# A change to a kernel

A Trainium2 kernel in raw Bass. Each change is traced through the code before it is run; then its result is given, and at the end why.

## The inputs

From the reference program:

~~~python
D_MODEL = 1024
BATCH = 1
SEQ = 1024
DEPTH = 1
HEAD_DIM = 64
SWA_Q_HEADS = 8
SWA_KV_HEADS = 2
SWA_WINDOW = 128
DIL_HEADS = 4
DIL_PAIRS = ((128, 1), (512, 4), (2048, 16))
MEM_HEADS = 4
MEM_LEN = 256
BLOCK = 128
ROPE_THETA = 10000.0
LN_EPS = 1e-5
RMS_EPS = 1e-6
DEEPNORM_ALPHA = (2 * DEPTH) ** 0.25
DEEPNORM_BETA = (8 * DEPTH) ** -0.25
W_A = SWA_Q_HEADS * HEAD_DIM
W_KV_A = SWA_KV_HEADS * HEAD_DIM
W_B = DIL_HEADS * HEAD_DIM
W_C = MEM_HEADS * HEAD_DIM
D_MIX = W_A + W_B + W_C
IN_SPLITS = (W_A, W_KV_A, W_KV_A, W_B, W_B, W_B, W_C, D_MIX)
D_IN = sum(IN_SPLITS)
kernel_name = "hymba_swa_sink_dilated_mem_deepnorm"
_drawn_inputs = setup_inputs
def setup_inputs(seed: int = 0) -> dict:
    key = jax.random.key(seed)
    ks = jax.random.split(key, 10)
    x = jax.random.normal(ks[0], (BATCH, SEQ, D_MODEL), jnp.float32)
    mem = jax.random.normal(ks[1], (BATCH, MEM_LEN, D_MODEL), jnp.float32)
    w_in = jax.random.normal(ks[2], (DEPTH, D_MODEL, D_IN), jnp.float32) * D_MODEL ** -0.5
    b_in = 0.02 * jax.random.normal(ks[3], (DEPTH, D_IN), jnp.float32)
    w_mem = jax.random.normal(ks[4], (DEPTH, D_MODEL, 2 * W_C), jnp.float32) * D_MODEL ** -0.5
    attn_sinks = 0.5 * jax.random.normal(ks[5], (DEPTH, SWA_Q_HEADS), jnp.float32)
    g_branch = 1.0 + 0.05 * jax.random.normal(ks[6], (DEPTH, D_MIX), jnp.float32)
    w_out = (jax.random.normal(ks[7], (DEPTH, D_MIX, D_MODEL), jnp.float32)
             * D_MIX ** -0.5 * DEEPNORM_BETA)
    ln_gain = 1.0 + 0.05 * jax.random.normal(ks[8], (DEPTH, D_MODEL), jnp.float32)
    ln_bias = 0.02 * jax.random.normal(ks[9], (DEPTH, D_MODEL), jnp.float32)
    return {"x": x, "mem": mem, "w_in": w_in, "b_in": b_in, "w_mem": w_mem,
            "attn_sinks": attn_sinks, "g_branch": g_branch, "w_out": w_out,
            "ln_gain": ln_gain, "ln_bias": ln_bias}
def setup_inputs(seed=0):
    import zlib
    import numpy as np
    out = dict(_drawn_inputs(seed))
    spreads = {}
    factors = {'attn_sinks': 8.0, 'g_branch': 3.866, 'ln_bias': 2.858}
    for name, (base, spread) in spreads.items():
        noise = np.random.default_rng([zlib.crc32(name.encode()), seed]).standard_normal(out[name].shape)
        drawn = base * np.exp(spread * noise) if base else spread * noise
        out[name] = __import__('jax').numpy.asarray(drawn.astype(out[name].dtype))
    for name, factor in factors.items():
        out[name] = (out[name] * factor).astype(out[name].dtype)
    return out
~~~

## The kernel

This version passes the check below. Parts that the changes do not touch are left out, as marked.

~~~python
from contextlib import ExitStack
import numpy as np
import concourse.bass as bass
from concourse import mybir
F32 = mybir.dt.float32
F32R = mybir.dt.float32r
ALU = mybir.AluOpType
ACT = mybir.ActivationFunctionType
AX = mybir.AxisListType
P = 128
SEQ = 1024
DM = 1024
MEM = 256
NB = SEQ // P
NBM = MEM // P
KT = DM // P
HD = 64
HA, GA = 8, 2
# ... lines 19 to 22 left out
DEPTH = 1
ALPHA = float((2 * DEPTH) ** 0.25)
# ... lines 25 to 28 left out
C = 256
HALF = 512
W_A, W_KV, W_B, W_C = HA * HD, GA * HD, HB * HD, HC * HD
# ... lines 32 to 37 left out
FT = (W_A + W_B + W_C) // P
# ... lines 39 to 43 left out
def units():
# ... lines 45 to 48 left out
        b = [("b", i, j, 1, i + 1) for j in range(HB)]
        c = [("c", i, 2 * j, 2, NBM) for j in range(HC // 2)]
        out += [a[0], b[0], a[1], b[1], a[2], b[2], a[3], b[3], c[0], c[1]]
# ... lines 52 to 66 stand in the diff
        return [(0, C * (heads - 1) + nk * P)]
    return [(c, min(c + HALF, nk * P)) for c in range(0, nk * P, HALF)]
def prob_tiles(u):
    kind, i, _, heads, nk = UNITS[u]
    if kind == "b":
        return [(0, t, t * P) for t in range(nk)]
    first = i + 1 - nk if kind == "a" else 0
    return [(hh, first + t, hh * C + t * P) for hh in range(heads) for t in range(nk)]
class Plan:
    def __init__(self):
# ... lines 77 to 81 left out
        self.key_jobs = [n for n, (c, _) in enumerate(self.jobs)
                         if self.chunks[c][0] in ("mk", "kva", "kb")]
        self.steps = [("rows", 0), ("rows", 1), ("rows", 2)]
        for n in range(len(self.jobs)):
# ... lines 86 to 88 left out
            if n - 1 in self.key_jobs:
                self.steps.append(("keys", self.key_jobs.index(n - 1)))
        wide, narrow = [], []
        for what, n in self.steps:
            if what == "rows":
# ... lines 94 to 100 stand in the diff
            if v < len(UNITS):
                narrow.append(("q", v))
            if 0 <= v - 1 < len(UNITS):
                wide += [("scores", v - 1, c) for c in range(len(key_chunks(v - 1)))]
            if 0 <= v - 2 < len(UNITS):
                for c in range(-(-len(prob_tiles(v - 2)) // 4)):
# ... lines 107 to 118 stand in the diff
          ident_d, rope_d, mask_a_d, mask_b_d, out):
    plan = Plan()
    jobs, kinds = plan.jobs, plan.chunks
    n_jobs, n_units = len(jobs), len(UNITS)
    with ExitStack() as ctx:
        def sem(name):
# ... lines 125 to 150 stand in the diff
        top = -(-nc.sbuf_base // 32) * 32
        def at(name, shape, dt, offset):
            return nc.alloc_sbuf_tensor_at(name, shape, dt, offset=offset)
        class Region:
            def __init__(self, size):
# ... lines 156 to 162 left out
        x_hi = at("x_hi", [P, KT, SEQ], F32R, r_x.base)
        x_lo = at("x_lo", [P, KT, SEQ], F32R, lo_half)
        wo_hi = at("wo_hi", [P, FT, DM], F32R, r_x.base)
        wo_raw = at("wo_raw", [P, FT, DM], F32, lo_half)
# ... lines 167 to 180 left out
        zt = at("zt", [P, FT, SEQ], F32, r_z.base)
# ... lines 182 to 187 left out
        gate = [r_s.base + s * 2 * nbytes(KT, P) for s in range(2)]
        g_hi = [at(f"g_hi{s}", [P, KT, P], F32R, o) for s, o in enumerate(gate)]
        g_raw = [at(f"g_raw{s}", [P, KT, P], F32, o + nbytes(KT, P)) for s, o in enumerate(gate)]
        g_lo = [at(f"g_lo{s}", [P, KT, P], F32R, o + nbytes(KT, P)) for s, o in enumerate(gate)]
        gain = at("gain", [P, DM], F32, r_s.base)
        bias = at("bias", [P, DM], F32, r_s.base + nbytes(DM))
        res = [at(f"res{s}", [P, DM], F32, r_s.base + (2 + s) * nbytes(DM)) for s in range(2)]
# ... lines 195 to 209 left out
        gate_e = [at(f"gate_e{s}", [P, HALF], F32, Region(nbytes(HALF)).base) for s in range(2)]
# ... lines 211 to 217 left out
        z_bias, neg_z_bias = small("z_bias", FT), small("neg_z_bias", FT)
# ... lines 219 to 226 left out
        square_out = at("square_out", [P, DM], mybir.dt.bfloat16, Region(2 * DM).base)
        stats, moments = small("stats", 2, 2, 6), small("moments", 2, 2)
        ln_log, ln_rstd, ln_shift = small("ln_log", 2), small("ln_rstd", 2), small("ln_shift", 2)
# ... lines 230 to 237 stand in the diff
            n = turns[key]
            return n, ring[n % len(ring)]
        def slot_of(c):
            return (c + 2) % 3
        def heads_view(ap, n):
            return ap.rearrange("p (h d) -> p h d", h=n)
# ... lines 244 to 247 left out
        def v_tile(u, t, hh):
            kind, _, h0, _, _ = UNITS[u]
# ... lines 250 to 254 left out
        def q_cols(u, hh):
            kind, _, h0, _, _ = UNITS[u]
# ... lines 257 to 268 left out
        block = ctx.enter_context(nc.Block())
        @block.sync
        def _(sp):
            def load_rows(r):
                if r >= 2:
                    sp.wait_ge(narrow_full, plan.narrow["rows", r - 2, 1] + 1)
                src = mem[0, r * P:(r + 1) * P, :] if r < NBM else \
                    x[0, (r - NBM) * P:(r - NBM + 1) * P, :]
                sp.dma_start(rows[r % 2][:, :], src).then_inc(rows_in[r % 2], 16)
            def load_chunk(c):
                if c >= 3:
                    sp.wait_ge(wide_full, plan.wide["job", plan.last_job[c - 3]] + 1)
                _, of_mem, col, _ = kinds[c]
                src = (w_mem if of_mem else w_in)[0, :, col:col + C]
                src = src.rearrange("(k p) n -> p k n", p=P)
                for h in range(2):
                    k = slice(h * KT // 2, (h + 1) * KT // 2)
                    sp.dma_start(w_raw[slot_of(c)][:, k, :], src[:, k, :])\
                      .then_inc(chunk_in[slot_of(c)][h], 16)
            def load_gate(f):
# ... lines 289 to 295 stand in the diff
            load_rows(0)
            sp.dma_start(ident[:, :], ident_d).then_inc(ident_in, 16)
            load_chunk(0)
# ... lines 299 to 303 left out
            sp.dma_start(b_row[:, :], b_in[0, 0:QKV].partition_broadcast(P)).then_inc(bias_in, 16)
            load_rows(4)
            sp.dma_start(rope[:, :, :], rope_d.rearrange("(b p) d -> p b d", p=P)).then_inc(rope_in, 16)
# ... lines 307 to 311 left out
            with nc.allow_non_contiguous_dma(reason="one value per partition"):
                sp.dma_start(z_bias[:, :], b_in[0, COL_Z:].rearrange("(f p) -> p f", p=P))\
                  .then_inc(gate_cols_in, 16)
                sp.dma_start(g_col[:, :], g_branch[0].rearrange("(f p) -> p f", p=P))\
                  .then_inc(gate_cols_in, 16)
            sp.dma_start(sink_row[:, :], sinks[0].partition_broadcast(P)).then_inc(sinks_in, 16)
            sp.dma_start(mask_a[:, :], mask_a_d).then_inc(masks_in, 16)
            sp.dma_start(mask_b[:, :], mask_b_d).then_inc(masks_in, 16)
            for c in range(4, len(kinds)):
# ... lines 321 to 328 stand in the diff
                if i >= 2:
                    sp.wait_ge(stored[i % 2], 16 * (i // 2))
                sp.dma_start(res[i % 2][:, :], x[0, i * P:(i + 1) * P, :]).then_inc(res_in[i % 2], 16)
            load_residual(0)
            load_residual(1)
            for i in range(NB):
                sp.wait_ge(finished, i + 1)
                sp.dma_start(out[0, i * P:(i + 1) * P, :], res[i % 2][:, :]).then_inc(stored[i % 2], 16)
                if i + 2 < NB:
                    load_residual(i + 2)
            for s in range(2):
# ... lines 340 to 352 stand in the diff
                    n, bank = bank_of(narrow, plan.narrow, ("rows", r, h))
                    if n >= 2:
                        pe.wait_ge(narrow_read[n % 2], n // 2)
# ... lines 356 to 359 left out
            def project(n):
# ... lines 361 to 363 left out
                pe.wait_ge(narrow_read[split % 2], split // 2 + 1)
                _, bank = bank_of(wide, plan.wide, ("job", n))
# ... lines 366 to 368 left out
                cols = slice(i * P, (i + 1) * P)
                for h in range(2):
                    pe.wait_ge(chunk_rounded, 2 * c + h + 1)
                    pe.wait_ge(chunk_split, 2 * c + h + 1)
                    for k in range(h * KT // 2, (h + 1) * KT // 2):
                        dst = bank[:, 0:C]
                        pe.matmul(dst, t_hi[:, k, cols], w_hi[s][:, k, :], start=(k == 0), stop=False)
                        pe.matmul(dst, t_hi[:, k, cols], w_lo[s][:, k, :], start=False, stop=False)
                        mm = pe.matmul(dst, t_lo[:, k, cols], w_hi[s][:, k, :], start=False, stop=(k == KT - 1))
                mm.then_inc(wide_full, 1)
            def transpose_keys(k):
                _, heads = key_dst(k)
                if k < NBM:
                    pe.wait_ge(h_read, plan.key_jobs[k] + 1)
# ... lines 383 to 385 left out
                if n >= 2:
                    pe.wait_ge(narrow_read[n % 2], n // 2)
                for h in range(heads):
                    twice = keys2[k % 2][:, h, :, :].rearrange("p a d -> p (a d)")
                    t = pe.transpose(bank[:, h * P:(h + 1) * P], twice, ident[:, :])
                t.then_inc(narrow_full, 1)
# ... lines 392 to 411 stand in the diff
                if n >= 2:
                    pe.wait_ge(narrow_read[n % 2], n // 2)
                pe.wait_ge(q_twice, u + 1)
                for hh in range(heads):
                    twice = q2[u % 2][:, hh, :, :].rearrange("p a d -> p (a d)")
                    t = pe.transpose(bank[:, hh * P:(hh + 1) * P], twice, ident[:, :])
                t.then_inc(narrow_full, 1)
            def score(u):
# ... lines 420 to 432 stand in the diff
                            dst = bank[:, hh * C:hh * C + nk * P]
                            keys = k_a[:, h // (HA // GA), (i + 1 - nk) * P:(i + 1) * P]
                        elif kind == "b":
                            dst, keys = bank[:, 0:hi - lo], k_b[:, h, lo:hi]
                        else:
                            dst, keys = bank[:, hh * C:(hh + 1) * C], k_c[:, h, :]
                        pe.matmul(dst, q_hi[u % 2][:, hh * P:(hh + 1) * P], keys, start=True, stop=False)
                        mm = pe.matmul(dst, q_lo[u % 2][:, hh * P:(hh + 1) * P], keys, start=False, stop=True)
                    mm.then_inc(wide_full, 1)
            def transpose_probs(u):
                pe.wait_ge(probs_ready, u + 1)
                tiles = prob_tiles(u)
                for c, _ in plan.pt_chunks(u):
                    n, bank = bank_of(narrow, plan.narrow, ("probs", u, c))
                    if n >= 2:
                        pe.wait_ge(narrow_read[n % 2], n // 2)
                    for j, (_, _, col) in enumerate(tiles[4 * c:4 * c + 4]):
                        t = pe.transpose(bank[:, j * P:(j + 1) * P], prob[u % 2][:, col:col + P], ident[:, :])
                    t.then_inc(narrow_full, 1)
            def times_v(u):
                heads = UNITS[u][3]
# ... lines 454 to 467 stand in the diff
            def transpose_y(i):
                pe.wait_ge(o_scaled, i + 1)
                for h in range(2):
                    n, bank = bank_of(narrow, plan.narrow, ("y", i, h))
                    if n >= 2:
                        pe.wait_ge(narrow_read[n % 2], n // 2)
                    for j in range(4):
# ... lines 475 to 514 stand in the diff
            def chunk_hi(c):
                s = slot_of(c)
                for h in range(2):
                    act.wait_ge(chunk_in[s][h], 16 * (c // 3 + 1))
                    k = slice(h * KT // 2, (h + 1) * KT // 2)
                    act.activation(w_hi[s][:, k, :], w_raw[s][:, k, :], ACT.Copy).then_inc(chunk_rounded, 1)
            def rows_hi(r):
                for h in range(2):
                    act.wait_ge(narrow_full, plan.narrow["rows", r, h] + 1)
                    _, bank = bank_of(narrow, plan.narrow, ("rows", r, h))
                    dst, i = (mem_hi, r) if r < NBM else (x_hi, r - NBM)
# ... lines 526 to 528 left out
            def keys_hi(k):
                dst, heads = key_dst(k)
                act.wait_ge(narrow_full, plan.narrow["keys", k] + 1)
                _, bank = bank_of(narrow, plan.narrow, ("keys", k))
                act.activation(dst, bank[:, 0:heads * P].rearrange("p (h t) -> p h t", h=heads), ACT.Copy)\
                   .then_inc(keys_rounded, 1)
            def gate_hi(f):
                act.wait_ge(gate_in[f % 2], 16 * (f // 2 + 1))
                act.activation(g_hi[f % 2][:, :, :], g_raw[f % 2][:, :, :], ACT.Copy).then_inc(gate_rounded, 1)
# ... lines 538 to 541 left out
            for what, n in plan.steps:
# ... lines 543 to 546 left out
                else:
                    for c, job in split_at.items():
                        if job == n:
                            chunk_hi(c)
                    if n == n_jobs - 4:
# ... lines 552 to 569 stand in the diff
                _, bank = bank_of(narrow, plan.narrow, ("q", u))
                if u >= 2:
                    act.wait_ge(wide_full, scores_turn(u - 2) + 1)
                act.activation(q_hi[u % 2][:, 0:heads * P], bank[:, 0:heads * P], ACT.Copy, scale=SCALE)\
                   .then_inc(q_rounded, 1)
            def unit_exp(u):
                kind, _, _, heads, nk = UNITS[u]
                s, r = u % 2, u % 4
                act.wait_ge(neg_max, u + 1)
                if kind == "c":
                    _, bank = bank_of(wide, plan.wide, ("scores", u, 0))
                    if u >= 2:
                        act.wait_ge(narrow_full, probs_turn(u - 2) + 1)
                if u >= 4:
                    act.wait_ge(o_done, u - 3)
                for hh in range(heads):
                    cols = slice(hh * C, hh * C + nk * P)
                    src = bank[:, cols] if kind == "c" else prob[s][:, cols]
                    e = act.activation(prob[s][:, cols], src, ACT.Exp, bias=nb[:, r, hh:hh + 1],
                                       accum_out=den[:, r, hh:hh + 1])
                e.then_inc(probs_ready, 1)
                if kind == "a":
                    act.wait_ge(sink_gap_ready, a_index[u] + 1)
                    act.activation(gap_exp[:, r, :], gap[:, r, :], ACT.Exp).then_inc(sink_exp_ready, 1)
            def unit_pt(u):
                for c, w in plan.pt_chunks(u):
                    if w % 2 == 0:
                        act.wait_ge(narrow_full, plan.narrow["probs", u, c] + 1)
                        n, bank = bank_of(narrow, plan.narrow, ("probs", u, c))
                        if w >= 4:
                            act.wait_ge(pv_done, plan.pt_unit[w - 4] + 1)
                        size = P * len(prob_tiles(u)[4 * c:4 * c + 4])
                        act.activation(prob_t[w % 4][:, 0:size], bank[:, 0:size], ACT.Copy).then_inc(narrow_read[n % 2], 1)
            def block_rms(i):
                act.wait_ge(o_done, UB * (i + 1))
                for j, (lo, n) in enumerate(((0, W_A), (W_A, W_B), (W_A + W_B, W_C))):
                    sqr = act.activation(square_out[:, lo:lo + n], qo[:, i, lo:lo + n], ACT.Square, scale=float(n) ** -0.5,
                                         accum_out=sq[:, i % 2, j:j + 1])
                sqr.then_inc(squares, 1)
                act.wait_ge(squares, i + 1)
# ... lines 610 to 638 stand in the diff
                    act.activation(ln_log[:, s:s + 1], moments[:, s, 1:2], ACT.Ln, bias=LN_EPS).then_inc(ln_logged, 1)
# ... lines 640 to 646 stand in the diff
                    act.activation(res[s][:, :], res[s][:, :], ACT.Identity, bias=ln_shift[:, s:s + 1],
                                   scale=ln_rstd[:, s:s + 1]).then_inc(normed, 1)
        @block.vector
        def _(dve):
            def rows_lo(r):
                for h in range(2):
# ... lines 653 to 655 left out
                    ks, cols = slice(4 * h, 4 * h + 4), slice(i * P, (i + 1) * P)
                    dve.tensor_tensor(lo[:, ks, cols], bank[:, :].rearrange("p (k t) -> p k t", k=4),
                                      f32(hi[:, ks, cols]), ALU.subtract).then_inc(narrow_read[n % 2], 1)
            def keys_lo(k):
                dst, heads = key_dst(k)
# ... lines 661 to 665 left out
            def finish_job(n):
# ... lines 667 to 690 left out
                if kind in ("kva", "kb", "q"):
# ... lines 692 to 701 left out
                    half = HD // 2
# ... lines 703 to 707 left out
                    if k is not None:
                        shape = [P, nh, 2, HD]
                        dve.tensor_tensor(keys2[k % 2][:, 0:nh, :, :], r3.unsqueeze(2).to_broadcast(shape),
                                          s3.unsqueeze(2).to_broadcast(shape), ALU.add).then_inc(keys_rotated, 1)
# ... lines 712 to 714 left out
            for what, n in plan.steps:
                {"rows": rows_lo, "job": finish_job, "keys": keys_lo}[what](n)
            dve.wait_ge(gate_cols_in, 32)
# ... lines 718 to 734 stand in the diff
                n, bank = bank_of(narrow, plan.narrow, ("q", u))
                if u >= 2:
                    dve.wait_ge(wide_full, scores_turn(u - 2) + 1)
                dve.scalar_tensor_tensor(q_lo[u % 2][:, 0:heads * P], bank[:, 0:heads * P], SCALE,
                                         f32(q_hi[u % 2][:, 0:heads * P]), ALU.mult, ALU.subtract)\
                   .then_inc(narrow_read[n % 2], 1)
            def unit_max(u):
                kind, i, h0, heads, nk = UNITS[u]
# ... lines 743 to 745 left out
                if kind == "c":
                    dve.wait_ge(wide_full, plan.wide["scores", u, 0] + 1)
                    _, bank = bank_of(wide, plan.wide, ("scores", u, 0))
# ... lines 749 to 753 left out
                for c, (lo, hi) in enumerate(key_chunks(u)):
                    dve.wait_ge(wide_full, plan.wide["scores", u, c] + 1)
                    _, bank = bank_of(wide, plan.wide, ("scores", u, c))
# ... lines 757 to 778 left out
            def unit_pt(u):
                for c, w in plan.pt_chunks(u):
                    if w % 2 == 1:
                        dve.wait_ge(narrow_full, plan.narrow["probs", u, c] + 1)
                        n, bank = bank_of(narrow, plan.narrow, ("probs", u, c))
                        if w >= 4:
                            dve.wait_ge(pv_done, plan.pt_unit[w - 4] + 1)
                        size = P * len(prob_tiles(u)[4 * c:4 * c + 4])
                        dve.tensor_copy(prob_t[w % 4][:, 0:size], bank[:, 0:size]).then_inc(narrow_read[n % 2], 1)
            def unit_out(u):
                kind, i, _, heads, _ = UNITS[u]
                r = u % 4
                dve.wait_ge(probs_ready, u + 1)
                total = den
                if kind == "a":
                    dve.wait_ge(sink_exp_ready, a_index[u] + 1)
                    dve.tensor_tensor(den_all[:, r, :], den[:, r, :], gap_exp[:, r, :], ALU.add)\
                       .then_inc(den_sum, 1)
                    dve.wait_ge(den_sum, a_index[u] + 1)
                    total = den_all
                dve.reciprocal(rden[:, r, 0:heads], total[:, r, 0:heads]).then_inc(den_rcp, 1)
                dve.wait_ge(den_rcp, u + 1)
# ... lines 801 to 841 stand in the diff
                        n, bank = bank_of(narrow, plan.narrow, ("y", i, h))
# ... lines 843 to 849 stand in the diff
                    for h in range(2):
                        bs = dve.bn_stats(stats[:, s, h, :], res[s][:, h * HALF:(h + 1) * HALF])
# ... lines 852 to 858 stand in the diff
                    dve.scalar_tensor_tensor(ln_shift[:, s:s + 1], moments[:, s, 0:1], -1.0, ln_rstd[:, s:s + 1],
                                             ALU.mult, ALU.mult).then_inc(ln_shift_ready, 1)
        @block.gpsimd
        def _(pool):
            for c in range(len(kinds)):
                s = slot_of(c)
                for h in range(2):
                    pool.wait_ge(chunk_rounded, 2 * c + h + 1)
# ... lines 867 to 876 stand in the diff
                    pool.wait_ge(narrow_full, plan.narrow["q", u - 2] + 1)
                q = heads_view(qo[:, i, q_cols(u, 0):q_cols(u, 0) + heads * HD], heads)
                pool.tensor_copy(q2[u % 2][:, 0:heads, :, :], q.unsqueeze(2).to_broadcast([P, heads, 2, HD]))\
                    .then_inc(q_twice, 1)
            pool.wait_ge(q_rotated, 3 * NB)
            pool.wait_ge(h_read, n_jobs)
            unit_q_twice(0)
# ... lines 884 to 896 stand in the diff
                        pool.wait_ge(ln_in, 32)
                    pool.wait_ge(normed, i + 1)
                    pool.tensor_tensor(res[s][:, :], res[s][:, :], gain[:, :], ALU.mult).then_inc(gained, 1)
                    pool.wait_ge(gained, i + 1)
                    pool.tensor_tensor(res[s][:, :], res[s][:, :], bias[:, :], ALU.add).then_inc(finished, 1)
# ... lines 902 to 930 left out
~~~

## The check

Each version is built for the chip and then run in the instruction-level simulator with its race detector on. The run must end, and the outputs must be finite and agree with the reference within bounds. A version can fail by a data race, a semaphore race, a deadlock, NaN or inf, wrong values, a read of memory that it has not written, or a refusal by the build. The simulator fills memory that was never written with NaN and refuses most reads of bytes that still belong to an earlier tile.

## Change 1, to the kernel above

~~~diff
--- before.py
+++ after.py
@@ -52,15 +52,28 @@
     return out
 UNITS = units()
 UB = len(UNITS) // NB
-AT_RMS, AT_SCALE, AT_Y, AT_YSPLIT, AT_OUT = UB + 3, UB + 4, UB + 5, UB + 6, UB + 7
-AT_RES0, AT_RES1 = AT_OUT + 5, AT_OUT + 10
-AT_STATS, AT_NORM = AT_OUT + 11, AT_OUT + 12
-ITERATIONS = UB * (NB - 1) + AT_NORM + 1
-WO_FIRST = 5
-PIECES = 10
-def block_at(v, at):
-    i, r = divmod(v - at, UB)
-    return i if r == 0 and 0 <= i < NB else None
+GATE_ITERATIONS = 2
+GATES = 2 * FT
+WO_FIRST = GATE_ITERATIONS * GATES + 2
+WO_TILES = 2
+OUT_ITERATIONS = [6] * (NB - 3) + [9, 6, 1]
+OUT_AT = [WO_FIRST + FT // WO_TILES]
+for block in range(1, NB):
+    OUT_AT.append(max(OUT_AT[-1] + OUT_ITERATIONS[block - 1], UB * (block + 1) + 8))
+RMS_AT = [v - 4 for v in OUT_AT]
+SCALE_AT = [v - 3 for v in OUT_AT]
+Y_AT = [v - 2 for v in OUT_AT]
+YSPLIT_AT = [v - 1 for v in OUT_AT]
+RES_AT = [[v + -(-n // 2) for v, n in zip(OUT_AT, OUT_ITERATIONS)],
+          [v + n for v, n in zip(OUT_AT, OUT_ITERATIONS)]]
+STATS_AT = RES_AT[1]
+NORM_AT = [v + 1 for v in STATS_AT]
+ITERATIONS = NORM_AT[-1] + 1
+def block_at(v, stage_at):
+    return stage_at.index(v) if v in stage_at else None
+def wo_tiles(v):
+    first = (v - WO_FIRST) * WO_TILES
+    return list(range(first, first + WO_TILES)) if 0 <= first < FT else []
 def key_chunks(u):
     kind, _, _, heads, nk = UNITS[u]
     if kind != "b":
@@ -94,7 +107,6 @@
                 narrow += [("rows", n, h) for h in range(2)]
             else:
                 (narrow if what == "keys" else wide).append((what, n))
-        wide += [("gate", n) for n in range(2 * FT)]
         self.pt_unit = []
         self.pt = {}
         for v in range(ITERATIONS):
@@ -107,12 +119,12 @@
                     self.pt[v - 2, c] = len(self.pt_unit)
                     self.pt_unit.append(v - 2)
                     narrow.append(("probs", v - 2, c))
-            if block_at(v, AT_Y) is not None:
-                narrow += [("y", block_at(v, AT_Y), h) for h in range(2)]
+            if block_at(v, Y_AT) is not None:
+                narrow += [("y", block_at(v, Y_AT), h) for h in range(2)]
         self.wide = {key: n for n, key in enumerate(wide)}
         self.narrow = {key: n for n, key in enumerate(narrow)}
         for n, key in enumerate(wide):
-            assert key[0] != "scores" or wide[n - 3][0] == "gate" or wide[n - 3][1] <= key[1] - 2
+            assert key[0] != "scores" or wide[n - 3][0] == "job" or wide[n - 3][1] <= key[1] - 2
     def pt_chunks(self, u):
         return [(c, self.pt[u, c]) for c in range(-(-len(prob_tiles(u)) // 4))]
 def layer(nc, x, mem, w_in, b_in, w_mem, sinks, g_branch, w_out, ln_gain, ln_bias,
@@ -125,26 +137,27 @@
             return ctx.enter_context(nc.semaphore(name))
         ident_in, bias_in, rope_in = sem("ident_in"), sem("bias_in"), sem("rope_in")
         gate_cols_in, sinks_in, masks_in = sem("gate_cols_in"), sem("sinks_in"), sem("masks_in")
-        wo_in, ln_in = sem("wo_in"), sem("ln_in")
+        wo_in, ln_in = [sem(f"wo_in{k}") for k in range(FT)], sem("ln_in")
         rows_in = [sem(f"rows_in{s}") for s in range(2)]
         chunk_in = [[sem(f"chunk_in{s}{h}") for h in range(2)] for s in range(3)]
         gate_in = [sem(f"gate_in{s}") for s in range(2)]
         res_in = [sem(f"res_in{s}") for s in range(2)]
         stored = [sem(f"stored{s}") for s in range(2)]
         wide_full, narrow_full = sem("wide_full"), sem("narrow_full")
+        gate_full, out_full = sem("gate_full"), sem("out_full")
         narrow_read = [sem(f"narrow_read{b}") for b in range(2)]
         rows_rounded, chunk_rounded, chunk_split = sem("rows_rounded"), sem("chunk_rounded"), sem("chunk_split")
         gate_rounded, gate_split, h_read = sem("gate_rounded"), sem("gate_split"), sem("h_read")
         rope_parts, keys_rotated, q_rotated = sem("rope_parts"), sem("keys_rotated"), sem("q_rotated")
         keys_rounded, negated, gate_exp = sem("keys_rounded"), sem("negated"), sem("gate_exp")
-        gate_plus_one, gate_inverted, gate_done = sem("gate_plus_one"), sem("gate_inverted"), sem("gate_done")
+        gate_logged, gate_sigmoid, gate_done = sem("gate_logged"), sem("gate_sigmoid"), sem("gate_done")
         q_twice, q_rounded, row_max = sem("q_twice"), sem("q_rounded"), sem("row_max")
         neg_max, sink_gap_ready, sink_exp_ready = sem("neg_max"), sem("sink_gap_ready"), sem("sink_exp_ready")
         probs_ready, pv_done, den_sum = sem("probs_ready"), sem("pv_done"), sem("den_sum")
         den_rcp, o_done = sem("den_rcp"), sem("o_done")
         squares, rms_logged, rms_ready = sem("squares"), sem("rms_logged"), sem("rms_ready")
         o_scaled, y_rounded, y_split = sem("o_scaled"), sem("y_rounded"), sem("y_split")
-        wo_rounded, wo_split, out_full = sem("wo_rounded"), sem("wo_split"), sem("out_full")
+        wo_rounded, wo_split = sem("wo_rounded"), sem("wo_split")
         res_sum, ln_part, ln_stats = sem("res_sum"), sem("ln_part"), sem("ln_stats")
         ln_logged, ln_rstd_ready, ln_shift_ready = sem("ln_logged"), sem("ln_rstd_ready"), sem("ln_shift_ready")
         normed, gained, finished = sem("normed"), sem("gained"), sem("finished")
@@ -230,8 +243,8 @@
         assert top <= nc.sbuf_usable_end, top
         wide = [ctx.enter_context(nc.psum_tensor(f"wide{b}", [P, HALF], F32)) for b in range(3)]
         narrow = [ctx.enter_context(nc.psum_tensor(f"narrow{b}", [P, HALF], F32)) for b in range(2)]
-        o_ps = [ctx.enter_context(nc.psum_tensor(f"o_ps{b}", [P, HALF], F32)) for b in range(2)]
-        out_ps = ctx.enter_context(nc.psum_tensor("out_ps", [P, HALF], F32))
+        long_ps = [ctx.enter_context(nc.psum_tensor(f"long_ps{b}", [P, HALF], F32)) for b in range(2)]
+        o_ps = ctx.enter_context(nc.psum_tensor("o_ps", [P, HALF], F32))
         def f32(ap):
             return ap.bitcast(F32)
         def bank_of(ring, turns, key):
@@ -289,7 +302,7 @@
                 if f < 2:
                     sp.wait_ge(wide_full, plan.wide["job", plan.last_job[6]] + 1)
                 else:
-                    sp.wait_ge(wide_full, plan.wide["gate", 2 * (f - 2) + 1] + 1)
+                    sp.wait_ge(gate_full, 2 * (f - 2) + 2)
                 src = w_in[0, :, COL_Z + f * P:COL_Z + (f + 1) * P]
                 sp.dma_start(g_raw[f % 2][:, :, :], src.rearrange("(k p) n -> p k n", p=P))\
                   .then_inc(gate_in[f % 2], 16)
@@ -321,8 +334,9 @@
                 load_chunk(c)
             for f in range(FT):
                 load_gate(f)
-            sp.wait_ge(wide_full, plan.wide["gate", 2 * FT - 1] + 1)
-            sp.dma_start(wo_raw[:, :, :], w_out[0].rearrange("(k p) n -> p k n", p=P)).then_inc(wo_in, 16)
+            sp.wait_ge(gate_full, GATES)
+            for k in range(FT):
+                sp.dma_start(wo_raw[:, k, :], w_out[0, k * P:(k + 1) * P, :]).then_inc(wo_in[k], 16)
             sp.dma_start(gain[:, :], ln_gain[0].partition_broadcast(P)).then_inc(ln_in, 16)
             sp.dma_start(bias[:, :], ln_bias[0].partition_broadcast(P)).then_inc(ln_in, 16)
             def load_residual(i):
@@ -340,13 +354,6 @@
                 sp.wait_ge(stored[s], 16 * (NB // 2))
         @block.tensor
         def _(pe):
-            def three_passes(dst, pairs):
-                last = len(pairs) - 1
-                for n, (s_hi, s_lo, m_hi, m_lo) in enumerate(pairs):
-                    pe.matmul(dst, s_hi, m_hi, start=(n == 0), stop=False)
-                    pe.matmul(dst, s_hi, m_lo, start=False, stop=False)
-                    mm = pe.matmul(dst, s_lo, m_hi, start=False, stop=(n == last))
-                return mm
             def transpose_rows(r):
                 pe.wait_ge(rows_in[r % 2], 16 * (r // 2 + 1))
                 for h in range(2):
@@ -392,20 +399,24 @@
             pe.wait_ge(ident_in, 16)
             for what, n in plan.steps:
                 {"rows": transpose_rows, "job": project, "keys": transpose_keys}[what](n)
-            for f in range(FT):
-                pe.wait_ge(gate_rounded, f + 1)
-                pe.wait_ge(gate_split, f + 1)
-                for h in range(2):
-                    n = 2 * f + h
-                    _, bank = bank_of(wide, plan.wide, ("gate", n))
-                    if n < 3:
-                        pe.wait_ge(h_read, n_jobs + n - 2)
-                    else:
-                        pe.wait_ge(gate_done, n - 2)
-                    cols = slice(h * HALF, (h + 1) * HALF)
-                    three_passes(bank[:, :], [(g_hi[f % 2][:, k, :], g_lo[f % 2][:, k, :], x_hi[:, k, cols],
-                                               x_lo[:, k, cols]) for k in range(KT)])\
-                        .then_inc(wide_full, 1)
+            def gate_products(v, part):
+                n, step = divmod(v, GATE_ITERATIONS)
+                f, h = divmod(n, 2)
+                shares = 2 * GATE_ITERATIONS
+                share = 2 * step + part
+                if share == 0:
+                    pe.wait_ge(gate_rounded, f + 1)
+                    pe.wait_ge(gate_split, f + 1)
+                    if n >= 2:
+                        pe.wait_ge(gate_done, n - 1)
+                cols = slice(h * HALF, (h + 1) * HALF)
+                dst = long_ps[n % 2][:, :]
+                for k in range(share * KT // shares, (share + 1) * KT // shares):
+                    pe.matmul(dst, g_hi[f % 2][:, k, :], x_hi[:, k, cols], start=(k == 0), stop=False)
+                    pe.matmul(dst, g_hi[f % 2][:, k, :], x_lo[:, k, cols], start=False, stop=False)
+                    mm = pe.matmul(dst, g_lo[f % 2][:, k, :], x_hi[:, k, cols], start=False, stop=(k == KT - 1))
+                if share == shares - 1:
+                    mm.then_inc(gate_full, 1)
             def transpose_q(u):
                 heads = UNITS[u][3]
                 n, bank = bank_of(narrow, plan.narrow, ("q", u))
@@ -420,13 +431,14 @@
                 kind, i, h0, heads, nk = UNITS[u]
                 split = plan.narrow["q", u]
                 pe.wait_ge(narrow_read[split % 2], split // 2 + 1)
+                if u == 0:
+                    pe.wait_ge(h_read, n_jobs)
+                    last = plan.narrow["keys", len(plan.key_jobs) - 1]
+                    pe.wait_ge(narrow_read[last % 2], last // 2 + 1)
                 if u >= 2:
                     pe.wait_ge(probs_ready, u - 1)
                 for c, (lo, hi) in enumerate(key_chunks(u)):
-                    n, bank = bank_of(wide, plan.wide, ("scores", u, c))
-                    since = n - plan.wide["scores", 0, 0]
-                    if since < 3:
-                        pe.wait_ge(gate_done, 2 * FT + since - 2)
+                    _, bank = bank_of(wide, plan.wide, ("scores", u, c))
                     for hh in range(heads):
                         h = h0 + hh
                         if kind == "a":
@@ -454,14 +466,14 @@
                 for c, _ in plan.pt_chunks(u):
                     n = plan.narrow["probs", u, c]
                     pe.wait_ge(narrow_read[n % 2], n // 2 + 1)
-                if u >= 2:
-                    pe.wait_ge(o_done, u - 1)
+                if u >= 1:
+                    pe.wait_ge(o_done, u)
                 tiles = prob_tiles(u)
                 for hh in range(heads):
                     mine = [(n, t) for n, (h, t, _) in enumerate(tiles) if h == hh]
                     for n, t in mine:
                         w = plan.pt[u, n // 4] % 4
-                        mm = pe.matmul(o_ps[u % 2][:, hh * HD:(hh + 1) * HD],
+                        mm = pe.matmul(o_ps[:, hh * HD:(hh + 1) * HD],
                                        prob_t[w][:, (n % 4) * P:(n % 4 + 1) * P], v_tile(u, t, hh),
                                        start=(n == mine[0][0]), stop=(n == mine[-1][0]))
                 mm.then_inc(pv_done, 1)
@@ -475,40 +487,44 @@
                         f = 4 * h + j
                         t = pe.transpose(bank[:, j * P:(j + 1) * P], qo[:, i, f * P:(f + 1) * P], ident[:, :])
                     t.then_inc(narrow_full, 1)
-            def project_out(i, piece):
-                half, p = divmod(piece, PIECES // 2)
+            def out_products(i, share, shares):
                 passes = [(y_hi[:, i, k, :], wo_hi, k) for k in range(FT)] + \
                          [(y_hi[:, i, k, :], wo_lo, k) for k in range(FT)] + \
                          [(y_lo[:, k, i * P:(i + 1) * P], wo_hi, k) for k in range(FT)]
-                if p == 0:
-                    pe.wait_ge(y_split, i + 1)
-                    pe.wait_ge(wo_split, FT)
-                    if 2 * i + half:
-                        pe.wait_ge(res_sum, 2 * i + half)
-                size = -(-len(passes) // (PIECES // 2))
-                for n in range(p * size, min((p + 1) * size, len(passes))):
-                    y, w, k = passes[n]
-                    mm = pe.matmul(out_ps[:, :], y, w[:, k, half * HALF:(half + 1) * HALF],
-                                   start=(n == 0), stop=(n == len(passes) - 1))
-                if p == PIECES // 2 - 1:
-                    mm.then_inc(out_full, 1)
-            pe.wait_ge(h_read, n_jobs)
-            last = plan.narrow["keys", len(plan.key_jobs) - 1]
-            pe.wait_ge(narrow_read[last % 2], last // 2 + 1)
+                total = 2 * len(passes)
+                for n in range(share * total // shares, (share + 1) * total // shares):
+                    half, p = divmod(n, len(passes))
+                    if n == 0:
+                        pe.wait_ge(y_split, i + 1)
+                        pe.wait_ge(wo_split, FT)
+                    if p == 0 and i == 0:
+                        pe.wait_ge(gate_done, GATES - 1 + half)
+                    if p == 0 and i > 0:
+                        pe.wait_ge(res_sum, 2 * i + half - 1)
+                    y, w, k = passes[p]
+                    mm = pe.matmul(long_ps[half][:, :], y, w[:, k, half * HALF:(half + 1) * HALF],
+                                   start=(p == 0), stop=(p == len(passes) - 1))
+                    if p == len(passes) - 1:
+                        mm.then_inc(out_full, 1)
+            def filler(v, part):
+                if v < GATE_ITERATIONS * GATES:
+                    gate_products(v, part)
+                for i in range(NB):
+                    if OUT_AT[i] <= v < OUT_AT[i] + OUT_ITERATIONS[i]:
+                        out_products(i, 2 * (v - OUT_AT[i]) + part, 2 * OUT_ITERATIONS[i])
             for v in range(ITERATIONS):
+                if 0 <= v - 1 < n_units:
+                    score(v - 1)
+                filler(v, 0)
                 if v < n_units:
                     transpose_q(v)
-                if 0 <= v - 1 < n_units:
-                    score(v - 1)
                 if 0 <= v - 2 < n_units:
                     transpose_probs(v - 2)
+                filler(v, 1)
                 if 0 <= v - 3 < n_units:
                     times_v(v - 3)
-                if block_at(v, AT_Y) is not None:
-                    transpose_y(block_at(v, AT_Y))
-                for p in range(PIECES):
-                    if block_at(v, AT_OUT + p) is not None:
-                        project_out(block_at(v, AT_OUT + p), p)
+                if block_at(v, Y_AT) is not None:
+                    transpose_y(block_at(v, Y_AT))
         @block.scalar
         def _(act):
             nc.scalar.preload_act_table_set("natural_log_exp_and_others")
@@ -552,18 +568,17 @@
                         gate_hi(0)
                     if n == n_jobs - 3:
                         gate_hi(1)
-            act.wait_ge(negated, 2)
-            for f in range(FT):
-                for h in range(2):
-                    n = 2 * f + h
-                    act.wait_ge(wide_full, plan.wide["gate", n] + 1)
-                    _, bank = bank_of(wide, plan.wide, ("gate", n))
-                    if n >= 2:
-                        act.wait_ge(gate_done, n - 1)
-                    act.activation(gate_e[n % 2][:, :], bank[:, :], ACT.Exp, bias=neg_z_bias[:, f:f + 1], scale=-1.0)\
-                       .then_inc(gate_exp, 1)
-                if f + 2 < FT:
-                    gate_hi(f + 2)
+            def half_sigmoid(n):
+                e = gate_e[n % 2][:, :]
+                if n >= 2:
+                    act.wait_ge(gate_done, n - 1)
+                act.wait_ge(gate_full, n + 1)
+                act.activation(e, long_ps[n % 2][:, :], ACT.Exp, bias=neg_z_bias[:, n // 2:n // 2 + 1], scale=-1.0)\
+                   .then_inc(gate_exp, 1)
+                act.wait_ge(gate_exp, n + 1)
+                act.activation(e, e, ACT.Ln, bias=1.0).then_inc(gate_logged, 1)
+                act.wait_ge(gate_logged, n + 1)
+                act.activation(e, e, ACT.Exp, scale=-1.0).then_inc(gate_sigmoid, 1)
             def unit_q_hi(u):
                 heads = UNITS[u][3]
                 act.wait_ge(narrow_full, plan.narrow["q", u] + 1)
@@ -610,29 +625,33 @@
                 act.activation(rms_log[:, i % 2, :], sq[:, i % 2, :], ACT.Ln, bias=RMS_EPS).then_inc(rms_logged, 1)
                 act.wait_ge(rms_logged, i + 1)
                 act.activation(rms[:, i % 2, :], rms_log[:, i % 2, :], ACT.Exp, scale=-0.5).then_inc(rms_ready, 1)
+            act.wait_ge(negated, 2)
             for v in range(ITERATIONS):
+                if 0 <= v - 1 < n_units:
+                    unit_exp(v - 1)
                 if v < n_units:
                     unit_q_hi(v)
-                if 0 <= v - 1 < n_units:
-                    unit_exp(v - 1)
                 if 0 <= v - 2 < n_units:
                     unit_pt(v - 2)
-                if 0 <= v - WO_FIRST < FT:
-                    k = v - WO_FIRST
-                    if k == 0:
-                        act.wait_ge(wo_in, 16)
-                        act.wait_ge(gate_cols_in, 32)
+                if v % GATE_ITERATIONS == GATE_ITERATIONS - 1 and v < GATE_ITERATIONS * GATES:
+                    half_sigmoid(v // GATE_ITERATIONS)
+                f, since = divmod(v, 2 * GATE_ITERATIONS)
+                if since == GATE_ITERATIONS and 1 <= f < FT - 1:
+                    gate_hi(f + 1)
+                for k in wo_tiles(v):
+                    act.wait_ge(gate_cols_in, 32)
+                    act.wait_ge(wo_in[k], 16)
                     act.activation(wo_hi[:, k, :], wo_raw[:, k, :], ACT.Copy, scale=g_col[:, k:k + 1])\
                        .then_inc(wo_rounded, 1)
-                i = block_at(v, AT_RMS)
+                i = block_at(v, RMS_AT)
                 if i is not None:
                     block_rms(i)
-                i = block_at(v, AT_YSPLIT)
+                i = block_at(v, YSPLIT_AT)
                 if i is not None:
                     n = plan.narrow["y", i, 1]
                     act.wait_ge(narrow_read[n % 2], n // 2 + 1)
                     act.activation(y_hi[:, i, :, :], zt[:, :, i * P:(i + 1) * P], ACT.Copy).then_inc(y_rounded, 1)
-                i = block_at(v, AT_STATS)
+                i = block_at(v, STATS_AT)
                 if i is not None:
                     s = i % 2
                     act.wait_ge(ln_stats, i + 1)
@@ -640,7 +659,7 @@
                     act.wait_ge(ln_logged, i + 1)
                     act.activation(ln_rstd[:, s:s + 1], ln_log[:, s:s + 1], ACT.Exp, scale=-0.5)\
                        .then_inc(ln_rstd_ready, 1)
-                i = block_at(v, AT_NORM)
+                i = block_at(v, NORM_AT)
                 if i is not None:
                     s = i % 2
                     act.wait_ge(ln_shift_ready, i + 1)
@@ -718,17 +737,11 @@
             dve.wait_ge(sinks_in, 16)
             dve.tensor_scalar(neg_z_bias[:, :], z_bias[:, :], -1.0, None, ALU.mult).then_inc(negated, 1)
             dve.tensor_scalar(neg_sink[:, :], sink_row[:, :], -1.0, None, ALU.mult).then_inc(negated, 1)
-            for n in range(2 * FT):
+            def half_silu(n):
                 f, h = divmod(n, 2)
-                _, bank = bank_of(wide, plan.wide, ("gate", n))
-                e = gate_e[n % 2]
-                dve.wait_ge(gate_exp, n + 1)
-                dve.tensor_scalar(e[:, :], e[:, :], 1.0, None, ALU.add).then_inc(gate_plus_one, 1)
-                dve.wait_ge(gate_plus_one, n + 1)
-                dve.reciprocal(e[:, :], e[:, :]).then_inc(gate_inverted, 1)
-                dve.wait_ge(gate_inverted, n + 1)
-                dve.scalar_tensor_tensor(zt[:, f, h * HALF:(h + 1) * HALF], bank[:, :], z_bias[:, f:f + 1], e[:, :],
-                                         ALU.add, ALU.mult).then_inc(gate_done, 1)
+                dve.wait_ge(gate_sigmoid, n + 1)
+                dve.scalar_tensor_tensor(zt[:, f, h * HALF:(h + 1) * HALF], long_ps[n % 2][:, :], z_bias[:, f:f + 1],
+                                         gate_e[n % 2][:, :], ALU.add, ALU.mult).then_inc(gate_done, 1)
             def unit_q_lo(u):
                 heads = UNITS[u][3]
                 dve.wait_ge(q_rounded, u + 1)
@@ -801,41 +814,42 @@
                 dve.wait_ge(pv_done, u + 1)
                 col = q_cols(u, 0)
                 dve.tensor_tensor(heads_view(qo[:, i, col:col + heads * HD], heads),
-                                  heads_view(o_ps[u % 2][:, 0:heads * HD], heads),
+                                  heads_view(o_ps[:, 0:heads * HD], heads),
                                   rden[:, r, 0:heads].unsqueeze(2).to_broadcast([P, heads, HD]), ALU.mult)\
                    .then_inc(o_done, 1)
             dve.wait_ge(negated, 2)
             dve.wait_ge(masks_in, 32)
             for v in range(ITERATIONS):
-                for at_res, half in ((AT_RES0, 0), (AT_RES1, 1)):
-                    i = block_at(v, at_res)
+                if 0 <= v - 4 < n_units:
+                    unit_out(v - 4)
+                if v % GATE_ITERATIONS == 0 and 0 < v <= GATE_ITERATIONS * GATES:
+                    half_silu(v // GATE_ITERATIONS - 1)
+                if 0 <= v - 1 < n_units:
+                    unit_max(v - 1)
+                if v < n_units:
+                    unit_q_lo(v)
+                if 0 <= v - 2 < n_units:
+                    unit_pt(v - 2)
+                for half in range(2):
+                    i = block_at(v, RES_AT[half])
                     if i is not None:
                         cols = slice(half * HALF, (half + 1) * HALF)
                         dve.wait_ge(res_in[i % 2], 16 * (i // 2 + 1))
                         dve.wait_ge(out_full, 2 * i + half + 1)
-                        dve.scalar_tensor_tensor(res[i % 2][:, cols], res[i % 2][:, cols], ALPHA, out_ps[:, :],
+                        dve.scalar_tensor_tensor(res[i % 2][:, cols], res[i % 2][:, cols], ALPHA, long_ps[half][:, :],
                                                  ALU.mult, ALU.add).then_inc(res_sum, 1)
-                if v < n_units:
-                    unit_q_lo(v)
-                if 0 <= v - 1 < n_units:
-                    unit_max(v - 1)
-                if 0 <= v - 2 < n_units:
-                    unit_pt(v - 2)
-                if 0 <= v - 3 < n_units:
-                    unit_out(v - 3)
-                if 0 <= v - WO_FIRST < FT:
-                    k = v - WO_FIRST
+                for k in wo_tiles(v):
                     dve.wait_ge(wo_rounded, k + 1)
                     dve.scalar_tensor_tensor(wo_lo[:, k, :], wo_raw[:, k, :], g_col[:, k:k + 1], f32(wo_hi[:, k, :]),
                                              ALU.mult, ALU.subtract).then_inc(wo_split, 1)
-                i = block_at(v, AT_SCALE)
+                i = block_at(v, SCALE_AT)
                 if i is not None:
                     dve.wait_ge(rms_ready, i + 1)
                     for j, (lo, n) in enumerate(((0, W_A), (W_A, W_B), (W_A + W_B, W_C))):
                         ts = dve.tensor_scalar(qo[:, i, lo:lo + n], qo[:, i, lo:lo + n], rms[:, i % 2, j:j + 1], None,
                                                ALU.mult)
                     ts.then_inc(o_scaled, 1)
-                i = block_at(v, AT_Y)
+                i = block_at(v, Y_AT)
                 if i is not None:
                     for h in range(2):
                         dve.wait_ge(narrow_full, plan.narrow["y", i, h] + 1)
@@ -843,7 +857,7 @@
                         z = zt[:, 4 * h:4 * h + 4, i * P:(i + 1) * P]
                         dve.tensor_tensor(z, bank[:, :].rearrange("p (f t) -> p f t", f=4), z, ALU.mult)\
                            .then_inc(narrow_read[n % 2], 1)
-                i = block_at(v, AT_STATS)
+                i = block_at(v, STATS_AT)
                 if i is not None:
                     s = i % 2
                     dve.wait_ge(res_sum, 2 * i + 2)
@@ -852,7 +866,7 @@
                     bs.then_inc(ln_part, 1)
                     dve.wait_ge(ln_part, i + 1)
                     dve.bn_aggr(moments[:, s, :], stats[:, s, :, :]).then_inc(ln_stats, 1)
-                i = block_at(v, AT_NORM)
+                i = block_at(v, NORM_AT)
                 if i is not None:
                     s = i % 2
                     dve.wait_ge(ln_rstd_ready, i + 1)
@@ -867,10 +881,12 @@
                     k = slice(h * KT // 2, (h + 1) * KT // 2)
                     pool.tensor_tensor(w_lo[s][:, k, :], w_raw[s][:, k, :], f32(w_hi[s][:, k, :]), ALU.subtract)\
                         .then_inc(chunk_split, 1)
-            for f in range(FT):
+            def gate_lo(f):
                 pool.wait_ge(gate_rounded, f + 1)
                 pool.tensor_tensor(g_lo[f % 2][:, :, :], g_raw[f % 2][:, :, :], f32(g_hi[f % 2][:, :, :]),
                                    ALU.subtract).then_inc(gate_split, 1)
+            gate_lo(0)
+            gate_lo(1)
             def unit_q_twice(u):
                 _, i, _, heads, _ = UNITS[u]
                 if u >= 2:
@@ -884,13 +900,16 @@
             for v in range(ITERATIONS):
                 if v + 1 < n_units:
                     unit_q_twice(v + 1)
-                i = block_at(v, AT_YSPLIT)
+                f, since = divmod(v, 2 * GATE_ITERATIONS)
+                if since == GATE_ITERATIONS and 1 <= f < FT - 1:
+                    gate_lo(f + 1)
+                i = block_at(v, YSPLIT_AT)
                 if i is not None:
                     pool.wait_ge(y_rounded, i + 1)
                     cols = slice(i * P, (i + 1) * P)
                     pool.tensor_tensor(y_lo[:, :, cols], zt[:, :, cols], f32(y_hi[:, i, :, :]), ALU.subtract)\
                         .then_inc(y_split, 1)
-                i = block_at(v, AT_NORM)
+                i = block_at(v, NORM_AT)
                 if i is not None:
                     s = i % 2
                     if i == 0:
~~~

### Trace

1. The diff, in order.
- Constants: `GATES`, `WO_FIRST`, `OUT_AT` and the other stage lists; `block_at` by list; `wo_tiles`.
- `Plan`: gates leave the wide ring; the y turns use `Y_AT`; the assert names "job".
- Semaphores: `wo_in` becomes 8, `gate_full`, `gate_logged`, `gate_sigmoid` are new, `gate_plus_one` and `gate_inverted` go.
- PSUM: `long_ps` of two banks, `o_ps` of one.
- SP: gate reload waits on `gate_full`; `wo_raw` comes in 8 DMAs.
- PE: `gate_products`, new first-use waits in `score`, `times_v` on one bank, `out_products`, `filler`, loop order.
- ACT: `half_sigmoid`, loop order, late `gate_hi`, `wo_tiles`. DVE: `half_silu`, `unit_out(v - 4)`, order. Pool: `gate_lo` in the loop.

2. Constants. FT = 1024/128 = 8, UB = 10, 80 units, GATES = 16, WO_FIRST = 34. `OUT_AT` = 38, 44, 50, 56, 62, 68, max(77, 78) = 78, max(84, 88) = 88. `RMS_AT` = 34, 40, 46, 52, 58, 64, 74, 84. `RES_AT[0]` = 41, 47, 53, 59, 65, 73, 81, 89; `RES_AT[1]` = 44, 50, 56, 62, 68, 77, 84, 89. NORM ends at 90, ITERATIONS = 91. Every list is strictly increasing, so `index` is unambiguous.

3. PSUM space: 3 + 2 + 2 + 1 = 8 banks of 2 KiB, exactly what the Trainium skill's PSUM page gives. No two accumulation groups are open in one bank: gates and out halves each own a whole `long_ps` bank until `stop`, and the heads in `o_ps` finish one after another.

4. Wide ring. Is a score bank free? For u = 0, `pe.wait_ge(h_read, n_jobs)` frees all job banks. With two-chunk b units the order is a(u-2), b0, b1, a(u): n-3 is unit u-2; for b1(u) it is b1(u-2); for the second c it is b0 two units back. The wait `probs_ready, u - 1` covers units to u-2. The assert holds, and units 0 to 2 use three different banks.

5. Gate trips on PE. v=0: n=0, shares 0 and 1 take k 0..3; v=1 takes k 4..7, `stop` at k=7 and `gate_full` = 1. v=4: n=2 waits `gate_done` 1, meaning gate 0's DVE read of bank 0 is over. v=31 ends n=15. Are `x_hi` and `x_lo` complete? The `project` wait `narrow_read[split % 2], split // 2 + 1` per row, and the later key transposes that reuse both narrow banks, come earlier on the PE.

6. Gate weights. f=2 is loaded after `gate_full` 2 (v=3), rounded by ACT at v=6 (f=1, since=2), split by Pool at v=6, used at v=8. The last, f=7, is rounded at v=26 and used at v=28. Overwriting `g_hi[0]` follows `gate_in`, hence `gate_full`. Each slot has one load in flight on its semaphore.

7. Sigmoid. ACT at v=2n+1: Exp, wait `gate_exp`, Ln with bias 1.0, wait `gate_logged`, Exp with scale -1. That gives 1/(1+e^-z), finite for these inputs. Slot `gate_e[n % 2]` is reused only after `gate_done` n-1. DVE at v=2n+2 reads `long_ps` as its single PSUM input after `gate_sigmoid`, so ACT and DVE do not meet in the bank. Exp and Ln share the preloaded set, as the Trainium skill's ScalarE page lists.

8. Does DVE read `zt` at v=36 before `half_silu(14)` and `(15)` have landed? The old code had PE wait for all gates first, and that wait is gone. The vector page warns that same-engine read-after-write needs more than program order. Here `o_scaled` is incremented at v=35, after `half_silu(15)` at v=32; `transpose_y` waits on `o_scaled` and DVE waits on its `narrow_full`. The chain relies on a later DVE increment covering earlier DVE writes, just as `ts.then_inc(o_scaled, 1)` covers three `tensor_scalar`. VectorE is strict FIFO, and four iterations of waited instructions lie between. The suspicion does not stand.

9. `o_ps` with one bank. `times_v(u)` at PE v=u+3 waits `o_done` u, produced by `unit_out(u-1)`, which is first on DVE at v=u+3. That needs only `pv_done` u from PE at v-1. A cycle? DVE finishing v-1 needs PE work up to `transpose_probs` and `filler` of v-1, which sit before `times_v` of v. No loop forms.

10. Other rings with `unit_out` later by one. `den` has four slots: `unit_exp(v-1)` waits `o_done` v-4, made by `unit_out(v-5)` at DVE v-1. `prob_t`: b1(u) needs `pv_done` of u-2 = v-4, from PE at v-1. Narrow order in the plan is q, probs, y, the same as PE's order.

11. Loop order within v. ACT's `unit_exp(v-1)` needs DVE `unit_max(v-1)`, which needs PE `score(v-1)`, first on PE, which needs `q_lo(v-1)` from DVE v-1. `transpose_probs` with two chunks needs q(v) read; ACT's `unit_q_hi(v)` and DVE's `unit_q_lo(v)` both precede `unit_pt`. ACT's `half_sigmoid` comes after its `unit_pt`, so `filler(v, 1)` is reached.

12. W_out. `gate_full` 16 precedes the DMAs that overwrite `x_lo`; ACT writes `wo_hi` over `x_hi` only after `wo_in[k]`. v=34 takes tiles 0 and 1, v=37 takes 6 and 7; PE at v=38 waits `wo_split` 8. `gain` and `res` lie in the 16 KiB of the gate slots, loaded after the same wait.

13. Output. Block 0: 12 shares of 4 matmuls, half 0 ends at v=40, DVE reads at 41. Half 0 waits `gate_done` 15 (gate 14, bank 0), half 1 waits 16. Block 5: 18 shares, half 0 ends within v=72, read at 73; half 0 waits `res_sum` 9, half 1 waits 10, made at v=65 and 68. Block 7: two shares of 24 at v=88, waits 13 and 14. `res_sum` and `out_full` rise in the same order.

14. RMS timing: unit 10i+9 leaves DVE at v=10i+13: 63 for i=5 against 64, 83 for i=7 against 84. Is `rms[i % 2]` overwritten too early? RMS(2) on ACT at v=46 follows YSPLIT(0) at v=37, whose `narrow_read` wait lies after SCALE(0).

15. Residuals: block 2 loads after `finished` 1 and `stored`, Pool at v=45, used at 53. Pool runs `unit_q_twice` before each blocking stage, so PE is fed.

16. The left-out layout lines could alias attention buffers with gate buffers, which now live together; the printed lines show no such alias, and `gate_e` has its own `Region`.

17. No fault was found. The riskiest access is the DVE read of `zt` at v=36, closed by `pe.wait_ge(o_scaled, i + 1)` with the following `narrow_full` wait. The unseen layout remains the main doubt. The forecast is that the version passes.

Verdict before the run: it passes the check (chance of passing: 82 in 100).

### Result

The version passed the check.

## Why change 1 passed

A near version failed with a data race:

~~~text
PsumBankConflict: PSUM bank conflict (core 0): DVE READ(o_bank) and the earlier PE WRITE(o_bank) both use PSUM bank 7, partitions 0-31, and nothing orders them: the earlier instruction is PE instruction #1664 and engine DVE is only synchronized with PE instructions through #1645.
Prior Instruction I-2364 :  PE Matmult wait:S[narrow_read1]>=22 out=[dt.float32@o_bank_set+128:[[512, 128], [1, 64]]] in=[dt.float32@v_b_64_set:[[2048, 128], [1, 64]], dt.float32@prob_t1_105_set:[[512, 128], [1, 128]]] start_tensor_calc=True stop_tensor_calc=True tile_size=(128, 128) tile_position=(0, 0)  update:S[pv_done]++1
[cut]
~~~

From that version to this one (the hunks that bear on the fault; 4 others are left out):

~~~diff
--- before.py
+++ after.py
@@ -241,6 +245,5 @@
         narrow = [ctx.enter_context(nc.psum_tensor(f"narrow{b}", [P, HALF], F32)) for b in range(2)]
         long_ps = [ctx.enter_context(nc.psum_tensor(f"long_ps{b}", [P, HALF], F32)) for b in range(2)]
-        o_bank = ctx.enter_context(nc.psum_tensor("o_bank", [P, HALF], F32))
-        o_ps = [o_bank[:, s * 2 * HD:(s + 1) * 2 * HD] for s in range(4)]
+        o_ps = ctx.enter_context(nc.psum_tensor("o_ps", [P, HALF], F32))
         def f32(ap):
             return ap.bitcast(F32)
@@ -464,6 +467,6 @@
                     n = plan.narrow["probs", u, c]
                     pe.wait_ge(narrow_read[n % 2], n // 2 + 1)
-                if u >= 4:
-                    pe.wait_ge(o_done, u - 3)
+                if u >= 1:
+                    pe.wait_ge(o_done, u)
                 tiles = prob_tiles(u)
                 for hh in range(heads):
@@ -471,5 +474,5 @@
                     for n, t in mine:
                         w = plan.pt[u, n // 4] % 4
-                        mm = pe.matmul(o_ps[u % 4][:, hh * HD:(hh + 1) * HD],
+                        mm = pe.matmul(o_ps[:, hh * HD:(hh + 1) * HD],
                                        prob_t[w][:, (n % 4) * P:(n % 4 + 1) * P], v_tile(u, t, hh),
                                        start=(n == mine[0][0]), stop=(n == mine[-1][0]))
@@ -813,5 +815,5 @@
                 col = q_cols(u, 0)
                 dve.tensor_tensor(heads_view(qo[:, i, col:col + heads * HD], heads),
-                                  heads_view(o_ps[u % 4][:, 0:heads * HD], heads),
+                                  heads_view(o_ps[:, 0:heads * HD], heads),
                                   rden[:, r, 0:heads].unsqueeze(2).to_broadcast([P, heads, HD]), ALU.mult)\
                    .then_inc(o_done, 1)
@@ -819,4 +821,6 @@
             dve.wait_ge(masks_in, 32)
             for v in range(ITERATIONS):
+                if 0 <= v - 4 < n_units:
+                    unit_out(v - 4)
                 if v % GATE_ITERATIONS == 0 and 0 < v <= GATE_ITERATIONS * GATES:
                     half_silu(v // GATE_ITERATIONS - 1)
@@ -827,6 +831,4 @@
                 if 0 <= v - 2 < n_units:
                     unit_pt(v - 2)
-                if 0 <= v - 3 < n_units:
-                    unit_out(v - 3)
                 for half in range(2):
                     i = block_at(v, RES_AT[half])
~~~

All attention units now share one PSUM bank, `o_ps`: PE writes unit u into it and DVE's `unit_out` reads it. In the printed code `if u >= 1: pe.wait_ge(o_done, u)` holds every `times_v` matmul of unit u until the DVE multiply of unit u-1 has raised `o_done`, and `dve.wait_ge(pv_done, u + 1)` holds that multiply until unit u-1's matmuls are complete. So the two engines alternate on the bank. No loop forms: `unit_out(v - 4)` opens DVE's iteration v and needs nothing later from PE than `times_v` of PE's iteration v-1.

The near version cut the same bank into four column slots and waited only `o_done, u - 3` from u = 4. That protects bytes, since a slot is free after four units, but it lets PE write one slot while DVE reads another. The message reports this: DVE's read and PE's write of `o_bank` both use bank 7, and DVE is synchronized only through PE #1645 while the write is #1664. The DVE instruction is cut off; likely it is `unit_out` of an earlier unit.

The deciding rule is in the message and on the skill's PSUM page: two engines must be ordered per bank and quadrant, not per address.

On a chip. No chip run of this version is shown, and a pass in the simulator leaves that open.

The trace in hindsight. The forecast was right. Step 9 decided it, by tying `times_v(u)` to `unit_out(u-1)`, but it used the wait only to test for a deadlock. Step 3 looked at accumulation groups, and step 17 named `zt` as the riskiest access, so DVE reading `o_ps` beside a PE write was never tested.

Step 9 is false in "DVE finishing v-1 needs PE work up to transpose_probs and filler of v-1": in `Y_AT` iterations DVE also waits for `transpose_y`, which PE issues after `times_v` of v-1. That is still before iteration v, so no loop forms.

The recounted schedules and waits of steps 2, 5, 6 and 13 hold. Step 16 rests on left-out layout lines; the pass settles that doubt for the simulator.

To carry over. When several tiles are packed into one PSUM bank, check that a semaphore separates one engine's writes from another engine's reads of the whole bank and quadrant; disjoint columns with a per-slot wait are not enough.
